# A change to a kernel

A Trainium2 kernel in Tile for eight cores. Each change is traced through the code before it is run; then its result is given, and at the end why.

## The inputs

From the reference program:

~~~python
D_MODEL = 2048
BATCH = 1
SEQ = 256
DEPTH = 1
CHUNK = 64
PLE_DIM = 256
EPS = 1e-6
GLA_HEADS = 4
GLA_DK = D_MODEL // (2 * GLA_HEADS)
GLA_DV = D_MODEL // GLA_HEADS
GLA_LOWRANK = 16
GLA_TAU = 16.0
DN_HEADS = 16
DN_DK = D_MODEL // DN_HEADS
DN_DV = D_MODEL // DN_HEADS
DN_CONV = 4
D_FF = 4 * D_MODEL
GLA_QK = GLA_HEADS * GLA_DK
GLA_V = GLA_HEADS * GLA_DV
DN_QK = DN_HEADS * DN_DK
DN_V = DN_HEADS * DN_DV
DN_QKV = 2 * DN_QK + DN_V
IN_SPLITS = (GLA_QK, GLA_QK, GLA_V, GLA_V, GLA_LOWRANK, DN_QKV, DN_V, DN_HEADS, DN_HEADS, D_MODEL, D_MODEL)
D_IN = 2 * GLA_QK + 2 * GLA_V + GLA_LOWRANK + DN_QKV + DN_V + 2 * DN_HEADS + 2 * D_MODEL
kernel_name = "hybrid_gla_gated_deltanet_block"
_first_inputs = setup_float32
~~~

## The kernel

This version passes the check below. Parts that the changes do not touch are left out, as marked.

~~~python
import numpy as np
import concourse.bass as bass
from concourse import mybir
A = mybir.AluOpType
AF = mybir.ActivationFunctionType
F32 = mybir.dt.float32
F16 = mybir.dt.float16
BF = mybir.dt.bfloat16
AX = ("core_a", "core_b", "hbm")
PAIR = ("core_a", "core_b")
GROUPS = [list(range(8))]
EPS = 1e-6
LIM = 40.0
C_GQ, C_GK, C_GV, C_GG, C_LR = 0, 1024, 2048, 4096, 6144
# ... lines 15 to 41 left out
    return np.concatenate(parts, axis=1).astype(np.float16)
# ... lines 43 to 48 left out
def _body(tc, nc, ins, outs, keep, work, wts, pacc, psm):
    V, S, G, T = nc.vector, nc.scalar, nc.gpsimd, nc.tensor
    def kt(shape, dt, name):
        return keep.tile(shape, dt, name=name)
    def wt(shape, dt, tag, bufs=None):
        return work.tile(shape, dt, name=tag, tag=tag, bufs=bufs)
    def wslot(shape):
        return wts.tile(shape, BF, name="w", tag="w")
    def big(shape, dt):
        return wts.tile(shape, dt, name="w", tag="w")
    def m2(shape, dt):
        return keep.tile(shape, dt, name="m2", tag="m2", bufs=6)
    def pa(shape=(128, 2, 256), dt=F32):
        return pacc.tile(list(shape), dt, name="acc", tag="acc")
    def ps(shape, dt=F32):
        return psm.tile(list(shape), dt, name="sm", tag="sm")
    S.preload_act_table_set("natural_log_exp_and_others")
    gall = [kt([8, 128], F32, f"gall{b}") for b in range(2)]
    landa = [kt([128, 8, 256], BF, f"landa{b}") for b in range(2)]
    landb = [kt([128, 8, 256], BF, f"landb{b}") for b in range(2)]
    mall = [t[:].bitcast(F16) for t in landa]
    yr = fall = landa
    a2 = a3 = landb
    s2 = [kt([8, 128], F32, f"s2{b}") for b in range(2)]
# ... lines 73 to 79 stand in the diff
        sem = next(sem_i)
        tot = 0
        for dst, src, pat, kind in items:
            tot += cc.remote_dma_broadcast_einops(dst[:], src, remote_sem=sem, **{kind: pat})
        return lambda: cc.wait_inc(sem, tot, acquire=[i[0][:] for i in items])
    x = ins["x"][0]
    xs = big([128, 2, 2048], BF)
    hT = big([128, 16, 256], F16)
# ... lines 88 to 91 left out
    S.dma_start(out=grow[:], in_=ins["g_mix"][0].rearrange("(k p) -> k p", p=128))
    glabr = kt([2, 128], BF, "glabr")
    S.dma_start(out=glabr[:], in_=ins["gla_b"][0].rearrange("(k p) -> k p", p=128))
    w2 = kt([16, 256], BF, "w2")
    S.dma_start(out=w2[:], in_=ins["gla_w2"][0])
    dtb = kt([128, 2], BF, "dtb")
    S.dma_start(out=dtb[:], in_=ins["dn_dt_bias"][0:1, :].to_broadcast([128, 2]))
    pid = nc.sync.partition_id()
    vpid = nc.vector.partition_id()
    id32 = kt([128, 128], F32, "id32")
    G.memset(id32[:], 0.0)
    G.affine_select(out=id32[:], in_=id32[:], compare_op=A.not_equal, fill=1.0, base=0, pattern=[[-1, 128]], channel_multiplier=1)
    id16 = kt([128, 128], F16, "id16")
    V.tensor_copy(id16[:], id32[:])
    idb = kt([128, 128], BF, "idb")
    V.tensor_copy(idb[:], id32[:])
    w_in = ins["w_in"][0]
    wtile = {}
    def wrows(ap):
# ... lines 111 to 117 stand in the diff
        t = kt(shape, dt, name)
        nc.sync.dma_start(out=t[:], in_=src)
        return t
    crow = kt([12, 256], BF, "crow")
    for part in range(3):
        nc.sync.dma_start(out=crow[part * 4:part * 4 + 4, :], in_=ins["dn_conv"][0][:, bass.ds(pid * 256 + part * 2048, 256)])
    load_w("dk", C_DQ + 2048)
    wsm = kt([128, 16, 48], BF, "wsm")
    nc.sync.dma_start(out=wsm[:, :, 0:16], in_=wrows(w_in[:, C_LR:C_LR + 16]))
    nc.sync.dma_start(out=wsm[:, :, 16:48], in_=wrows(w_in[:, C_DA:C_DA + 32]))
    alog = small([128, 2], "alog", ins["dn_a_log"][0:1, :].to_broadcast([128, 2]))
    load_w("dq", C_DQ)
# ... lines 130 to 139 stand in the diff
                      in_=ins["gla_norm"][0:1, bass.ds((pid % 2) * 256, 256)].rearrange("a (k p) -> (a k) p", p=128))
    nc.sync.dma_start(out=vrow[6:7, :], in_=ins["dn_norm"][0:1, :])
    nc.sync.dma_start(out=vrow[0:2, :], in_=ins["g_mlp"][0].rearrange("(k p) -> k p", p=128))
    nc.sync.dma_start(out=vrow[2:4, :], in_=ins["g_ple"][0].rearrange("(k p) -> k p", p=128))
    load_w("z", C_DZ)
    nrm = kt([128, 640], BF, "nrm")
    nc.sync.dma_start(out=nrm[:, 0:512], in_=ins["gla_norm"][0:1, :].to_broadcast([128, 512]))
    nc.sync.dma_start(out=nrm[:, 512:640], in_=ins["dn_norm"][0:1, :].to_broadcast([128, 128]))
    load_w("gb", C_GB)
    xo = small([128, 2, 256], "xo", x[:, bass.ds(pid * 256, 256)].rearrange("(b p) c -> p b c", p=128))
    load_w("gg", C_GG)
    pp = small([128, 2, 256], "pp", ins["p"][0, 0].rearrange("(b p) c -> p b c", p=128))
    wpj = small([128, 2, 256], "wpj", wrows(ins["w_ple_proj"][0]))
    load_w("ga", C_GA)
    gfb = small([128, 256], "gfb", ins["g_final"][:].rearrange("(a c) -> a c", a=1).to_broadcast([128, 256]))
    wo = wslot([128, 16, 256])
    nc.sync.dma_start(out=wo[:], in_=wrows(ins["w_out"][0]))
    wu = [wslot([128, 16, 256]) for _ in range(4)]
# ... lines 158 to 168 stand in the diff
    V.memset(ones32[:], 1.0)
    epsc = kt([128, 4], F32, "epsc")
    V.memset(epsc[:, 0:1], EPS)
    V.memset(epsc[:, 1:2], 1.0)
    V.memset(epsc[:, 2:3], -0.5 * float(np.log(128.0)))
    V.memset(epsc[:, 3:4], -0.5)
    eps_ap = epsc[:, 0:1]
# ... lines 176 to 184 left out
    for b in range(2):
# ... lines 186 to 190 left out
        for q in range(4):
# ... lines 192 to 195 left out
            hs = slice(b * 128, b * 128 + 128)
# ... lines 197 to 207 left out
    pcv = ps([128, 2, 12], BF)
    for t in range(2):
        T.transpose(pcv[:, t, :], crow[:, t * 128:(t + 1) * 128], idb[0:12, 0:12])
    V.tensor_scalar(cw[:, :, 0:4], pcv[:, :, 0:4], 0.5, None, A.mult)
    V.tensor_copy(cw[:, :, 4:8], pcv[:, :, 4:8])
    V.tensor_scalar(cw[:, :, 8:12], pcv[:, :, 8:12], 0.5, None, A.mult)
    pgb_ = ps([128, 2], BF)
# ... lines 215 to 221 stand in the diff
        return P.tile("mis", lambda: psm.tile(list(shape), dt, name="sm", tag="sm"))
    def wk_t(pool, shape, dt=F32):
        n = {"zc": 2, "cv": 2, "f4": 6, "hw": 4}[pool]
        return P.tile(pool, lambda: work.tile(list(shape), dt, name=pool, tag=pool, bufs=n))
    def mm(n, cnt=1, fp32=False):
        return cnt * max(n / 1950.0 * (4 if fp32 else 1), 0.02)
    def ac(n, ps_=False, ap=False):
# ... lines 229 to 235 stand in the diff
        for t in range(2):
            acc = acc_t([128, 256])
            res.append(acc)
            for k0 in range(0, 16, 2):
                def fn(t=t, acc=acc, k0=k0):
                    for k in range(k0, k0 + 2):
                        if rows:
                            T.matmul(acc()[:], hT[:, k, t * 128:(t + 1) * 128], w[:, k, :], start=(k == 0), stop=(k == 15))
                        else:
                            T.matmul(acc()[:], w[:, k, t * 128:(t + 1) * 128], hT[:, k, :], start=(k == 0), stop=(k == 15))
                P.op("T", mm(256, 2), fn, r=["hT"], w=[acc], at=AT_[name])
        return res
# ... lines 248 to 250 left out
        def fn(b=b):
            for k in range(16):
                T.matmul(psml()[:, b, :], hT[:, k, b * 128:(b + 1) * 128], wsm[:, k, :], start=(k == 0), stop=(k == 15))
        P.op("T", 0.35, fn, r=["hT"], w=[psml], at=AT_["sm"], boost=30)
    sm = kt([128, 2, 20], F32, "smp")
    def fn():
        V.tensor_copy(sm[:, :, 0:16], psml()[:, :, 0:16])
        V.tensor_copy(sm[:, :, 16:18], psml()[:, :, bass.ds(vpid * 2 + 16, 2)])
        V.tensor_copy(sm[:, :, 18:20], psml()[:, :, bass.ds(vpid * 2 + 32, 2)])
# ... lines 260 to 265 left out
    P.op("V", 0.07, lambda: V.tensor_tensor(av[:], sm[:, :, 16:18], dtb[:].unsqueeze(1).to_broadcast([128, 2, 2]), A.add), r=["sm"], w=["av"])
    P.op("V", 0.07, lambda: V.tensor_scalar(be[:], sm[:, :, 18:20], -LIM, None, A.max), r=["sm"], w=["be"])
# ... lines 268 to 271 left out
    P.op("V", 0.07, lambda: V.scalar_tensor_tensor(sp[:], av[:], 0.0, sp[:], A.max, A.add), r=["av"], w=["sp"])
    P.op("V", 0.07, lambda: V.scalar_tensor_tensor(gt[:], sp[:], -1.0, ea[:].unsqueeze(1).to_broadcast([128, 2, 2]), A.mult, A.mult), r=["sp", "ea"], w=["gt"])
# ... lines 274 to 277 left out
    def fn():
        T.matmul(pgc()[:, 0, :], U32[:, 0:128], gt[:, 0, :], start=True, stop=True)
        T.matmul(pgc()[:, 1, :], U32[:, 128:256], gt[:, 0, :], start=True, stop=False)
        T.matmul(pgc()[:, 1, :], U32[:, 0:128], gt[:, 1, :], start=False, stop=True)
    P.op("T", 0.3, fn, r=["gt"], w=[pgc], at=15.5)
    gcol = kt([128, 2, 2], F32, "gcol")
    P.op("V", 0.07, lambda: V.tensor_copy(gcol[:], pgc()[:]), r=[pgc], w=["gcol"])
    E16 = [[kt([128, 256 - 128 * b], F16, f"E{hd}{b}") for b in range(2)] for hd in range(2)]
    for hd in range(2):
        pgb = mis_t([128, 256])
        def fn(hd=hd, pgb=pgb):
            T.matmul(pgb()[:, 0:128], gt[:, 0, hd:hd + 1].to_broadcast([128, 128]), U32[:, 0:128], start=True, stop=True)
            T.matmul(pgb()[:, 128:256], gt[:, 0, hd:hd + 1].to_broadcast([128, 128]), U32[:, 128:256], start=True, stop=False)
            T.matmul(pgb()[:, 128:256], gt[:, 1, hd:hd + 1].to_broadcast([128, 128]), U32[:, 0:128], start=False, stop=True)
# ... lines 292 to 295 left out
            P.op("V", dv(W, ap=True), lambda d=d, W=W, pgb=pgb, b=b, hd=hd: V.tensor_scalar(d()[:, 0:W], pgb()[:, 128 * b:256], gcol[:, b, hd:hd + 1], 0.0, A.subtract, A.min), r=[pgb, "gcol"], w=[d])
            P.op("S", ac(W), lambda d=d, W=W: S.activation(d()[:, 0:W], d()[:, 0:W], AF.Exp), w=[d])
            P.op("G", 0.15 + W * 0.0019, lambda d=d, W=W, b=b, hd=hd: G.tensor_tensor(E16[hd][b][:], d()[:, 0:W], INCL[:, 0:W], A.mult), r=[d], w=[f"E{hd}{b}"], at=15.5)
    lrT = kt([16, 256], F16, "lrT")
    plr = mis_t([16, 256])
    def fn():
        for b in range(2):
            T.transpose(plr()[:, b * 128:(b + 1) * 128], sm[:, b, 0:16], id32[:])
    P.op("T", 0.35, fn, r=["sm"], w=[plr])
    P.op("V", 0.33, lambda: V.tensor_copy(lrT[:], plr()[:]), r=[plr], w=["lrT"])
# ... lines 306 to 309 left out
    qe = [wk_t("f4", [128, 256]) for t in range(2)]
# ... lines 311 to 315 left out
        P.op("V", dv(256, ap=True), lambda pf=pf, mn=mn, t=t: V.tensor_scalar(mn()[:], pf()[:], glab[:, t:t + 1], 0.0, A.add, A.min), r=[pf], w=[mn])
        P.op("S", ac(256), lambda lg=lg: S.activation(lg()[:], lg()[:], AF.Exp, scale=-1.0), w=[lg])
        P.op("S", ac(256, ap=True), lambda lg=lg: S.activation(lg()[:], lg()[:], AF.Ln, bias=one_ap), w=[lg, "ln"])
        P.op("V", 0.58, lambda lg=lg, mn=mn, t=t: V.tensor_tensor_scan(cum[:, t, :], mn()[:], lg()[:], 0.0, A.add, A.subtract), r=[lg, mn], w=[("cum", t)])
        def fn(t=t):
            V.tensor_scalar(refn[:, t, :, 0], mid[:, t, :, 31], -1.0 / 16, None, A.mult)
            V.tensor_scalar(refn[:, t, :, 1], mid[:, t, :, 31], 1.0 / 16, None, A.mult)
        P.op("V", 0.2, fn, r=[("cum", t)], w=[("refn", t)])
        def fn(t=t):
            for n in range(4):
                S.activation(qe[t]()[:, n * 64:(n + 1) * 64], cum[:, t, n * 64:(n + 1) * 64], AF.Exp, bias=refn[:, t, n, 0:1], scale=1.0 / 16)
        P.op("S", 0.96, fn, r=[("cum", t), ("refn", t)], w=[qe[t]])
    def conv(acc, part):
        zc = [wk_t("zc", [128, 260]) for t in range(2)]
        c = [wk_t("cv", [128, 256]) for t in range(2)]
        for t in range(2):
            def fn(t=t):
                V.memset(zc[t]()[:, 0:3], 0.0)
# ... lines 334 to 337 left out
                P.op("V", dv(256, ap=True), lambda t=t, tap=tap: V.scalar_tensor_tensor(c[t]()[:], zc[t]()[:, tap:tap + 256], cw[:, t, part * 4 + tap:part * 4 + tap + 1], c[t]()[:], A.mult, A.add), r=[zc[t]], w=[c[t]])
# ... lines 339 to 346 left out
    for hd in range(2):
        e = wk_t("f4", [128, 256])
        c = ck[hd]
        P.op("V", dv(256, True), lambda e=e, c=c: V.tensor_scalar(e()[:], c()[:], -LIM, None, A.max), r=[c], w=[e])
# ... lines 351 to 353 left out
        P.op("V", dv(256), lambda e=e, c=c, hd=hd: V.tensor_tensor(kf[:, hd, :], c()[:], e()[:], A.mult), r=[e, c], w=[("kf", hd)])
# ... lines 355 to 357 left out
        def fn(pks=pks, ksq=ksq):
            for b in range(2):
                T.matmul(pks()[:, b:b + 1], ksq()[:, b * 128:(b + 1) * 128], onesb[:, 0:1], start=True, stop=True)
# ... lines 361 to 363 left out
        P.op("V", 0.07, lambda hd=hd: V.tensor_tensor(wk[:, :, hd], rk[:, :, hd], be[:, :, hd], A.mult), r=[("rk", hd), "be"], w=[("wk", hd)])
        P.op("V", 0.07, lambda hd=hd: V.tensor_scalar(nrk[:, :, hd], rk[:, :, hd], -1.0, None, A.mult), r=[("rk", hd)], w=[("nrk", hd)])
        pbw = mis_t([128, 256])
        def fn(pbw=pbw, hd=hd):
            for b in range(2):
                T.matmul(pbw()[:, b * 128:(b + 1) * 128], wk[:, b, hd:hd + 1].to_broadcast([128, 128]), id16[:], start=True, stop=True)
        P.op("T", mm(128, 2), fn, r=[("wk", hd)], w=[pbw])
        P.op("V", dv(256), lambda pbw=pbw, hd=hd: V.tensor_tensor(kb[:, hd, :], kf[:, hd, :], pbw()[:], A.mult), r=[pbw, ("kf", hd)], w=[("kb", hd)])
# ... lines 372 to 375 left out
            P.op("V", dv(W, ap=True), lambda pk=pk, b=b, hd=hd, W=W: V.scalar_tensor_tensor(NT[b][:, hd, :], pk()[:, 0:W], nrk[:, b, hd:hd + 1], E16[hd][b][:], A.mult, A.mult), r=[pk, ("nrk", hd), f"E{hd}{b}"], w=[(f"NT{b}", hd)])
# ... lines 377 to 383 left out
        def fn():
            for hd in range(2):
                T.matmul(p()[:, hd, 0, :], l0(hd), r0_(hd), start=True, stop=True)
                T.matmul(p()[:, hd, 1, :], l1(hd), r1_(hd), start=True, stop=True)
# ... lines 388 to 394 left out
        Pm, X = sol_t("P", b, 2), sol_t("X", b, 2)
        P.op("V", dv(256, True), lambda Pm=Pm, b=b: V.tensor_tensor(Pm()[:, :, 1, :], NT[b][:, :, 0:128], BD16.unsqueeze(1).to_broadcast([128, 2, 128]), A.mult), r=[f"NT{b}"], w=[(Pm, 1)])
        pt = mis_t([128, 2, 128], F16)
        def fn(pt=pt, Pm=Pm):
            for hd in range(2):
                T.transpose(pt()[:, hd, :], Pm()[:, hd, 1, :], id16[:])
# ... lines 401 to 403 left out
            P.op("G", 0.62, lambda b=b, l=l: G.tensor_tensor(OFFT[b][l][:], NT[b][:, :, 0:128], OFFM[l].unsqueeze(1).to_broadcast([128, 2, 128]), A.mult), r=[f"NT{b}"], w=[f"off{b}{l}"])
        P.op("V", dv(512, True), lambda Pm=Pm, X=X: V.tensor_tensor(X()[:], Pm()[:], I4, A.add), r=[Pm], w=[X])
# ... lines 406 to 417 left out
                P.op("V", dv(512), lambda X2=X2, X=X, px=px: V.tensor_tensor(X2()[:], px()[:], X()[:], A.add), r=[px, X], w=[X2])
                st[b][1] = X2
    for l in range(3):
        for b in range(2):
            X = st[b][1]
            py = mis_t([128, 2, 128])
            def fn(py=py, X=X, b=b, l=l):
                for hd in range(2):
                    T.matmul(py()[:, hd, :], OFFT[b][l][:, hd, :], X()[:, hd, 0, :], start=True, stop=True)
            P.op("T", mm(128, 2), fn, r=[X, f"off{b}{l}"], w=[py])
            Y = wk_t("hw", [128, 2, 128], F16)
# ... lines 429 to 432 left out
                P.op("V", dv(512), lambda X2=X2, X=X, px=px: V.tensor_tensor(X2()[:], px()[:], X()[:], A.add), r=[px, X], w=[X2])
                st[b][1] = X2
            else:
                px = mis_t([128, 2, 128])
                def fn(px=px, Y=Y, X=X):
                    for hd in range(2):
                        T.matmul(px()[:, hd, :], Y()[:, hd, :], X()[:, hd, 1, :], start=True, stop=True)
                P.op("T", mm(128, 2), fn, r=[X, Y], w=[px])
                XI = kt([128, 2, 128], F16, f"XI{b}")
                P.op("V", dv(256), lambda XI=XI, px=px, X=X: V.tensor_tensor(XI[:], px()[:], X()[:, :, 1, :], A.add), r=[px, X], w=[f"XI{b}"])
# ... lines 443 to 446 left out
        P.op("V", dv(256), lambda: V.scalar_tensor_tensor(out[:, t, :], e()[:], 1.0, c()[:], A.add, A.mult), r=[e, c], w=[(key, t)])
# ... lines 448 to 452 left out
    for hd in range(2):
# ... lines 454 to 459 left out
            P.op("V", dv(W, ap=True), lambda pq=pq, b=b, hd=hd, W=W: V.scalar_tensor_tensor(PT[b][:, hd, :], pq()[:, 0:W], rk[:, b, hd:hd + 1], E16[hd][b][:], A.mult, A.mult), r=[pq, ("rk", hd), f"E{hd}{b}"], w=[(f"PT{b}", hd)])
# ... lines 461 to 464 left out
    for hd in range(2):
        silu2(cv_[hd], vf, "vf", hd)
        pvr = mis_t([128, 2, 128], F16)
        def fn(hd=hd, pvr=pvr):
            for b in range(2):
                T.transpose(pvr()[:, b, :], vf[:, hd, b * 128:(b + 1) * 128], id16[:])
# ... lines 471 to 474 left out
    vcol = kt([128, 7], F32, "vcol")
    P.op("T", 0.03, lambda: T.transpose(pv()[:], vrow[:], idb[0:7, 0:7]), w=[pv], at=34.0)
    P.op("V", 0.07, lambda: V.tensor_copy(vcol[:], pv()[:]), r=[pv], w=["vcol"])
    gmlp, gple, glan, dnn = vcol[:, 0:2], vcol[:, 2:4], vcol[:, 4:6], vcol[:, 6:7]
    gmx = kt([128, 2], F32, "gmx")
    nn = kt([128, 3], F32, "nn")
    P.op("V", 0.75, lambda: V.tensor_reduce(gmx[:, 0:1], nrm[:], axis=mybir.AxisListType.X, op=A.max, apply_absolute_value=True), w=["gmx"], at=37.0)
    def fn():
        V.tensor_scalar(gmx[:, 0:1], gmx[:, 0:1], 1e-30, None, A.max)
        V.reciprocal(gmx[:, 1:2], gmx[:, 0:1])
# ... lines 485 to 499 stand in the diff
        for t in range(2):
            ke = wk_t("f4", [128, 256])
            P.op("S", ac(W, ap=True), lambda ke=ke, n=n, t=t, W=W: S.activation(ke()[:, 0:W], cum[:, t, 0:W], AF.Exp, bias=refn[:, t, n, 1:2], scale=-1.0 / 16), r=[("cum", t), ("refn", t)], w=[ke])
            P.op("V", dv(W), lambda ke=ke, n=n, t=t, W=W: V.tensor_tensor(kin[n][:, t, :], ke()[:, 0:W], gks[:, t, 0:W], A.mult), r=[ke, ("gks", t)], w=[(f"kin{n}", t)])
    agv = proj("gv", rows=True)
    gv = kt([128, 2, 256], F16, "gv")
    for b in range(2):
# ... lines 507 to 513 left out
            def fn(psc=psc, n=n, b=b, r=r):
                for t in range(2):
                    T.matmul(psc()[0:r, :], kin[n][:, t, b * 128:b * 128 + r], qin[:, t, n * 64:(n + 1) * 64], start=(t == 0), stop=(t == 1))
# ... lines 517 to 520 left out
                P.op("V", 0.14, lambda psc=psc, n=n, b=b, r=r: V.tensor_tensor(AT[0:r, b, n * 64:(n + 1) * 64], psc()[0:r, :], U32[0:r, (n % 2) * 64:(n % 2) * 64 + 64], A.mult), r=[psc], w=[("AT", n)])
# ... lines 522 to 525 left out
    for h in range(2):
        hs = slice(h * 128, h * 128 + 128)
        pog = mis_t([128, 2, 128])
        def fn(pog=pog, h=h, hs=hs):
            for t in range(2):
                for b in range(h + 1):
                    T.matmul(pog()[:, t, :], gv[:, b, t * 128:(t + 1) * 128], AT[:, b, hs], start=(b == 0), stop=(b == h))
# ... lines 533 to 537 left out
        def fn(pgs=pgs, gsq=gsq):
            for t in range(2):
                T.matmul(pgs()[:], onesb[:, 0:1], gsq()[:, t, :], start=(t == 0), stop=(t == 1))
# ... lines 541 to 556 left out
        def fn():
            for hd in range(2):
                T.matmul(out()[:, hd, :], l(hd), r_(hd), start=True, stop=True)
# ... lines 560 to 567 left out
    for h in range(2):
        hs = slice(h * 128, h * 128 + 128)
        pod = mis_t([128, 2, 128])
        def fn(pod=pod, h=h, hs=hs):
            for hd in range(2):
                T.matmul(pod()[:, hd, :], vn[0][:, hd, :], PT[0][:, hd, hs], start=True, stop=(h == 0))
                if h:
                    T.matmul(pod()[:, hd, :], vn[1][:, hd, :], PT[1][:, hd, :], start=False, stop=True)
# ... lines 576 to 580 left out
        def fn(pn=pn, osq=osq, hs=hs):
            for hd in range(2):
                T.matmul(pn()[:, hd:hd + 1], osq()[:, hd, :], onesb[:, 0:1], start=True, stop=False)
                T.matmul(pn()[:, hd:hd + 1], qsq[:, hd, hs], onesb[:, 0:1], start=False, stop=True)
# ... lines 585 to 589 left out
        def fn(prd=prd, rd=rd):
            for hd in range(2):
                T.matmul(prd()[:, hd, :], rd[:, hd:hd + 1].to_broadcast([128, 128]), id32[:], start=True, stop=True)
        P.op("T", 0.53, fn, r=[f"rd{h}"], w=[prd])
        P.op("V", dv(256, ap=True), lambda prd=prd, hs=hs: V.scalar_tensor_tensor(od[:, :, hs], od[:, :, hs], nn[:, 2:3], prd()[:], A.mult, A.mult), r=[prd, "nn"], w=[("od", h)])
    mx = [kt([128, 2, 128], F16, f"mx{h}") for h in range(2)]
    for h in range(2):
        hs = slice(h * 128, h * 128 + 128)
        terms = []
        for sname, gname, o, ok in (("z", "gb", od, "od"), ("gg", "ga", og, "og")):
            accs = []
            for name in (sname, gname):
                acc = acc_t([128, 2, 128])
                accs.append(acc)
                w = wtile[name]
                for t in range(2):
                    for k0 in range(0, 16, 4):
# ... lines 607 to 616 stand in the diff
            P.op("S", ac(256, True), lambda e1=e1, p=accs[1]: S.activation(e1()[:], p()[:], AF.Tanh, scale=0.5), r=[accs[1], "ln"], w=[e1])
# ... lines 618 to 765 stand in the diff
        self.pool, self.make, self.obj, self.left, self.live = pool, make, None, 0, False
    def __call__(self):
        if self.obj is None:
            self.obj = self.make()
        return self.obj
class _Op:
    pass
class _Plan:
    def __init__(self, caps):
        self.caps, self.ops, self.seen = dict(caps), [], {}
    def tile(self, pool, make):
        return _Tile(pool, make)
    def op(self, eng, dur, fn, r=(), w=(), at=0.0, boost=0.0, after=0.0):
        o = _Op()
        o.eng, o.dur, o.fn, o.at, o.boost, o.after = eng, dur, fn, at, boost, after
        o.preds, o.succs, o.tiles = set(), set(), set()
        for keys, wr in ((r, False), (w, True)):
            for k in keys:
                base, sub = k if isinstance(k, tuple) else (k, None)
                if isinstance(base, _Tile):
                    o.tiles.add(base)
                hist = self.seen.setdefault(base, [])
                for p, psub, pw in hist:
                    if p is not o and (wr or pw) and (sub is None or psub is None or sub == psub):
                        o.preds.add(p)
                hist.append((o, sub, wr))
        for t in o.tiles:
            t.left += 1
        for p in o.preds:
            p.succs.add(o)
        o.idx = len(self.ops)
        self.ops.append(o)
        return o
    def lat(self, p, o):
        return p.after + ((0.0 if p.eng == "T" else 0.08) if p.eng == o.eng else 0.14)
    def run(self, start):
# ... lines 802 to 806 left out
        for o in self.ops:
            o.wait, o.rt = len(o.preds), o.at
# ... lines 809 to 855 left out
~~~

## The check

Each version is built for the chip and then run in the instruction-level simulator with its race detector on. The run must end, and the outputs must be finite and agree with the reference within bounds. A version can fail by a data race, a semaphore race, a deadlock, NaN or inf, wrong values, a read of memory that it has not written, or a refusal by the build. The simulator fills memory that was never written with NaN and refuses most reads of bytes that still belong to an earlier tile. Tile gives a tile its slot at its first write; tiles of one tag take their slots in the order in which the code first writes them, while other ready work may be reordered; a deadlock over slots is found when the kernel is built.

## Change 1, to the kernel above

~~~diff
--- before.py
+++ after.py
@@ -73,7 +73,7 @@
     s3 = [kt([8, 128], F32, f"s3{b}") for b in range(2)]
     fsa = [kt([128, 8, 1], F32, f"fsa{b}") for b in range(2)]
     outs_all = [t[:] for l in (gall, landa, landb, s2, s3, fsa) for t in l]
-    ctx = tc.collective(replica_groups=GROUPS, shared_outs=outs_all, sems=12)
+    ctx = tc.collective(replica_groups=GROUPS, shared_outs=outs_all, sems=19)
     cc = ctx.__enter__()
     sem_i = iter(cc.sems)
     def send(*items, **kw):
@@ -111,7 +111,7 @@
         return ap.rearrange("(k p) c -> p k c", p=128)
     def load_w(name, base, hd=False):
         t = wslot([128, 16, 256])
-        off = (pid // 2) * 256 + base if hd else pid * 256 + base
+        off = (pid // 2) * 256 + (pid % 2) * 1024 + base if hd else pid * 256 + base
         nc.sync.dma_start(out=t[:], in_=wrows(w_in[:, bass.ds(off, 256)]))
         wtile[name] = t
     def small(shape, name, src, dt=BF, dst=None):
@@ -130,10 +130,9 @@
     ctab = nc.inline_tensor(_const_table())
     c16 = small([128, 768], "c16", ctab[:, :], F16)
     load_w("dv", C_DQ + 4096)
-    load_w("gk", C_GK, True)
+    load_w("g", C_GQ, True)
     seltab = nc.inline_tensor(np.array([[1.0 if r // 2 == c // 2 else 0.0 for r in range(8)] for c in range(8)], np.float32), name="seltab")
     selc = small([8, 1], "selc", seltab[bass.ds(pid, 1), :].rearrange("a b -> b a"), F32)
-    load_w("gq", C_GQ, True)
     load_w("gv", C_GV)
     vrow = kt([7, 128], BF, "vrow")
     nc.sync.dma_start(out=vrow[4:6, :],
@@ -158,11 +157,10 @@
     for q in range(4):
         nc.sync.dma_start(out=wu[q][:], in_=wrows(ins["w_up"][0][:, q * 256:(q + 1) * 256]))
     wd = [wslot([128, 8, 512]) for _ in range(4)]
-    late = []
-    for q in range(4):
-        late.append(nc.sync.dma_start(out=wd[q][:], in_=wrows(ins["w_down"][0][:, q * 512:(q + 1) * 512])))
     wg = wslot([128, 16, 256])
-    late.append(nc.sync.dma_start(out=wg[:], in_=wrows(ins["w_ple_gate"][0])))
+    late = [(wd[q][:], wrows(ins["w_down"][0][:, q * 512:(q + 1) * 512])) for q in range(4)]
+    late.append((wg[:], wrows(ins["w_ple_gate"][0])))
+    nc.sync.dma_start(out=late[0][0], in_=late[0][1])
     onesb = kt([128, 128], BF, "onesb")
     V.memset(onesb[:], 1.0)
     ones32 = kt([8, 128], F32, "ones32")
@@ -215,7 +213,7 @@
     T.transpose(pgb_[:], glabr[:], idb[0:2, 0:2])
     glab = kt([128, 2], F32, "glab")
     V.tensor_copy(glab[:], pgb_[:])
-    P = _Plan({"acc": 4, "mis": 4, "zc": 2, "cv": 2, "f4": 6, "hw": 4})
+    P = _Plan({"acc": 4, "mis": 4, "zc": 2, "cv": 2, "f4": 6, "hw": 4, "mm": 3})
     def acc_t(shape):
         return P.tile("acc", lambda: pacc.tile(list(shape), F32, name="acc", tag="acc"))
     def mis_t(shape, dt=F32):
@@ -229,7 +227,7 @@
         return (0.05 if ps_ else 0.10) + n * 0.00083 + (0.1 if ap else 0)
     def dv(n, fast=False, ap=False):
         return 0.07 + n * (0.00052 if fast else 0.00104) + (0.06 if ap else 0)
-    AT_ = {"dk": 8.3, "sm": 10.0, "dq": 13.7, "dv": 18.5, "gk": 21.7, "gq": 25.0, "gv": 28.3, "z": 31.5, "gb": 35.0, "gg": 38.5, "ga": 42.0}
+    AT_ = {"dk": 8.3, "sm": 10.0, "dq": 13.7, "dv": 18.5, "g": 21.7, "gv": 25.0, "z": 28.5, "gb": 32.0, "gg": 35.5, "ga": 39.0}
     def proj(name, hs=None, rows=False):
         w = wtile[name]
         res = []
@@ -485,15 +483,18 @@
         V.tensor_scalar(nn[:, 0:2], glan, gmx[:, 1:2], 0.25, A.mult, A.mult)
         V.tensor_scalar(nn[:, 2:3], dnn, gmx[:, 1:2], 0.25, A.mult, A.mult)
     P.op("V", 0.6, fn, r=["vcol", "gmx"], w=["nn"])
-    agk = proj("gk")
-    gks = m2([128, 2, 256], F32)
-    V.memset(gks[:, 0, 0:1], 0.0)
+    ag = proj("g")
+    g16 = kt([128, 2, 256], F16, "g16")
     for t in range(2):
-        P.op("S", ac(256, True), lambda t=t: S.copy(gks[:, t, :], agk[t]()[:]), r=[agk[t]], w=[("gks", t)])
-    agq = proj("gq")
+        P.op("S", ac(256, True), lambda t=t: S.copy(g16[:, t, :], ag[t]()[:]), r=[ag[t]], w=[("g16", t)])
+    qkl = [landa[1][:].bitcast(F16), landb[1][:].bitcast(F16)]
+    P.op("G", 0.3, lambda: send(*[(qkl[t], g16[:, t, :], "R p f -> S p R f", "repeat") for t in range(2)])(), r=["g16"], w=["qkl", "send"], after=7.0)
+    vq = (vpid // 2) * 2
     qin = kt([128, 2, 256], BF, "qin")
+    gks = kt([128, 2, 256], F16, "gks")
     for t in range(2):
-        P.op("V", dv(256), lambda t=t: V.scalar_tensor_tensor(qin[:, t, :], agq[t]()[:], 1.0 / 16, qe[t]()[:], A.mult, A.mult), r=[agq[t], qe[t]], w=[("qin", t)])
+        P.op("V", dv(256), lambda t=t: V.scalar_tensor_tensor(qin[:, t, :], qkl[t][:, bass.ds(vq, 1), :].rearrange("p o f -> p (o f)"), 1.0 / 16, qe[t]()[:], A.mult, A.mult), r=["qkl", qe[t]], w=[("qin", t)])
+        P.op("V", 0.2, lambda t=t: V.tensor_copy(gks[:, t, :], qkl[t][:, bass.ds(vq + 1, 1), :].rearrange("p o f -> p (o f)")), r=["qkl"], w=[("gks", t)])
     kin = [kt([128, 2, 64 * (n + 1)], BF, f"kin{n}") for n in range(4)]
     for n in range(4):
         W = 64 * (n + 1)
@@ -607,10 +608,9 @@
                         def fn(acc=acc, w=w, t=t, k0=k0, hs=hs):
                             for k in range(k0, k0 + 4):
                                 T.matmul(acc()[:, t, :], w[:, k, t * 128:(t + 1) * 128], hT[:, k, hs], start=(k == 0), stop=(k == 15))
-                        P.op("T", mm(128, 4), fn, r=["hT"], w=[acc], at=AT_[name], boost=6 - 6 * h)
+                        P.op("T", mm(128, 4), fn, r=["hT"], w=[acc], at=AT_[name], boost=0)
             e2, e1 = wk_t("f4", [128, 2, 128]), wk_t("f4", [128, 2, 128])
             m_ = P.tile("mm", lambda: work.tile([128, 2, 128], F32, name="mm", tag="mm", bufs=3))
-            P.caps["mm"] = 3
             P.op("S", ac(256, True), lambda e2=e2, p=accs[0]: S.activation(e2()[:], p()[:], AF.Tanh, scale=0.5), r=[accs[0], "ln"], w=[e2])
             P.op("V", dv(256), lambda e2=e2, p=accs[0], m_=m_: V.scalar_tensor_tensor(m_()[:], e2()[:], 1.0, p()[:], A.add, A.mult), r=[e2, accs[0]], w=[m_])
             P.op("V", dv(256), lambda m_=m_, o=o, hs=hs: V.tensor_tensor(m_()[:], m_()[:], o[:, :, hs], A.mult), r=[(ok, h)], w=[m_])
@@ -618,148 +618,184 @@
             P.op("V", dv(256), lambda e1=e1, m_=m_: V.scalar_tensor_tensor(m_()[:], e1()[:], 1.0, m_()[:], A.add, A.mult), r=[e1], w=[m_])
             terms.append(m_)
         P.op("V", dv(256), lambda a=terms[0], b=terms[1], h=h: V.tensor_tensor(mx[h][:], a()[:], b()[:], A.add), r=terms, w=[f"mx{h}"])
-        P.op("G", 0.1, lambda h=h: send((mall[h], mx[h][:].rearrange("p t s -> p (t s)"), "R p f -> S p R f", "repeat"))(), r=[f"mx{h}"], w=["send"], boost=10 - 10 * h)
-    with tc.manual_schedule(engines={T.engine, S.engine, V.engine, G.engine}):
-        P.run({"T": 10.9, "S": 12.0, "V": 11.8, "G": 8.0})
-    pxo = ps([128, 2, 256], BF)
+        P.op("G", 0.1, lambda h=h: send((mall[h], mx[h][:].rearrange("p t s -> p (t s)"), "R p f -> S p R f", "repeat"))(), r=[f"mx{h}"], w=["send"], boost=5 - 5 * h)
+    xoT = kt([128, 2, 256], BF, "xoT")
+    xog = m2([128, 2, 256], F32)
+    V.memset(xog[:, 0, 0:1], 0.0)
+    gg2 = kt([128, 2], F32, "gg2")
+    P.op("V", 0.07, lambda: V.tensor_scalar(gg2[:], gmlp, gmx[:, 0:1], None, A.mult), r=["vcol", "nn"], w=["gg2"])
     for t in range(2):
-        for b in range(2):
-            T.transpose(pxo[:, t, b * 128:(b + 1) * 128], xo[:, b, t * 128:(t + 1) * 128], idb[:])
-    xoT = kt([128, 2, 256], BF, "xoT")
-    V.tensor_copy(xoT[:], pxo[:])
+        px = mis_t([128, 256], BF)
+        def fn(t=t, px=px):
+            for b in range(2):
+                T.transpose(px()[:, b * 128:(b + 1) * 128], xo[:, b, t * 128:(t + 1) * 128], idb[:])
+        P.op("T", mm(128, 2), fn, w=[px], at=44.0)
+        P.op("S", ac(256, True), lambda t=t, px=px: S.copy(xoT[:, t, :], px()[:]), r=[px], w=[("xoT", t)])
+        P.op("V", 0.2, lambda t=t: V.tensor_scalar(xog[:, t, :], xoT[:, t, :], gmlp[:, t:t + 1], None, A.mult), r=[("xoT", t), "vcol"], w=[("xog", t)])
     ppT = kt([128, 2, 256], BF, "ppT")
-    ppp = ps([128, 2, 256], BF)
     for t in range(2):
-        for b in range(2):
-            T.transpose(ppp[:, t, b * 128:(b + 1) * 128], pp[:, b, t * 128:(t + 1) * 128], idb[:])
-    V.tensor_copy(ppT[:], ppp[:])
-    ppj = ps([128, 2, 256])
+        px = mis_t([128, 256], BF)
+        def fn(t=t, px=px):
+            for b in range(2):
+                T.transpose(px()[:, b * 128:(b + 1) * 128], pp[:, b, t * 128:(t + 1) * 128], idb[:])
+        P.op("T", mm(128, 2), fn, w=[px], at=48.0)
+        P.op("S", ac(256, True), lambda t=t, px=px: S.copy(ppT[:, t, :], px()[:]), r=[px], w=[("ppT", t)])
+    prj = m2([128, 2, 256], F32)
+    prg_ = m2([128, 2, 256], F32)
+    V.memset(prj[:, 0, 0:1], 0.0)
+    V.memset(prg_[:, 0, 0:1], 0.0)
     for b in range(2):
-        for k in range(2):
-            T.matmul(ppj[:, b, :], ppT[:, k, b * 128:(b + 1) * 128], wpj[:, k, :], start=(k == 0), stop=(k == 1))
-    prj_ = m2([128, 2, 256], F32)
-    V.tensor_scalar(prj_[:], ppj[:], 0.5, None, A.mult)
+        px = mis_t([128, 256])
+        def fn(b=b, px=px):
+            for k in range(2):
+                T.matmul(px()[:], ppT[:, k, b * 128:(b + 1) * 128], wpj[:, k, :], start=(k == 0), stop=(k == 1))
+        P.op("T", mm(256, 2), fn, r=["ppT"], w=[px], at=52.0)
+        P.op("S", ac(256, True), lambda b=b, px=px: S.activation(prj[:, b, :], px()[:], AF.Copy, scale=0.5), r=[px], w=[("prj", b)])
+        P.op("G", 0.75, lambda b=b: G.tensor_tensor(prg_[:, b, :], prj[:, b, :], gfb[:], A.mult), r=[("prj", b)], w=[("prg", b)], at=75.0)
     x2 = m2([128, 2, 256], F32)
+    x2g = m2([128, 2, 256], F32)
     x3 = m2([128, 2, 256], F32)
+    x4 = [kt([128, 256], F32, f"x4{b}") for b in range(2)]
     r2 = [kt([128, 128], F32, f"r2{h}") for h in range(2)]
-    def gather_rows(xt, gcol_, hs, dst, dsum, label):
-        pay = kt([128, 2, 128], BF, "pay" + label)
+    paid = {}
+    def gather_rows(src, cols, add, akey, hs, dst, dsum, nm, h, dkey):
+        pay = kt([128, 2, 128], BF, f"pay{nm}{h}")
         for t in range(2):
-            p_ = S.activation(pay[:, t, :], xt[:, t, hs], AF.Copy, scale=gcol_[:, t:t + 1])
-        sq = wt([128, 2, 128], BF, "csqh")
-        V.tensor_tensor(sq[:], xt[:, :, hs], xt[:, :, hs], A.mult)
-        pss = ps([1, 128])
-        for t in range(2):
-            T.matmul(pss[:], onesb[:, 0:1], sq[:, t, :], start=(t == 0), stop=(t == 1))
-        ssr = kt([1, 128], F32, "ssr" + label)
-        V.tensor_copy(ssr[:], pss[:])
-        send((dst, pay[:].rearrange("p t s -> p (t s)"), "R p f -> S p R f", "repeat"),
-             (dsum, ssr[:], "R p f -> S (R p) f", "repeat"))()
-        return p_
+            def fn(t=t):
+                paid[nm, h] = V.scalar_tensor_tensor(pay[:, t, :], src()[:, t, :], cols[:, t:t + 1], add[:, t, hs], A.mult, A.add)
+            P.op("V", dv(128, ap=True), fn, r=[src, akey], w=[(f"pay{nm}{h}", t)], boost=3)
+        P.op("G", 0.1, lambda: send((dst, pay[:].rearrange("p t s -> p (t s)"), "R p f -> S p R f", "repeat"))(), r=[f"pay{nm}{h}"], w=[dkey, "send"], after=2.3)
+    def sum_rows(xt, xkey, hs, dsum, nm, h, dkey):
+        sq = wk_t("hw", [128, 2, 128], BF)
+        P.op("S", ac(256), lambda: S.activation(sq()[:], xt[:, :, hs], AF.Square), r=[xkey], w=[sq])
+        pss = mis_t([1, 128])
+        def fn():
+            for t in range(2):
+                T.matmul(pss()[:], onesb[:, 0:1], sq()[:, t, :], start=(t == 0), stop=(t == 1))
+        P.op("T", mm(128, 2), fn, r=[sq], w=[pss])
+        ssr = kt([1, 128], F32, f"ssr{nm}{h}")
+        P.op("V", 0.2, lambda: V.tensor_copy(ssr[:], pss()[:]), r=[pss], w=[f"ssr{nm}{h}"])
+        P.op("G", 0.1, lambda: send((dsum, ssr[:], "R p f -> S (R p) f", "repeat"))(), r=[f"ssr{nm}{h}"], w=[dkey, "send"], after=2.0)
     for h in range(2):
         hs = slice(h * 128, h * 128 + 128)
-        pw = pa((128, 2, 128))
+        pw = acc_t([128, 2, 128])
         for t in range(2):
-            for k in range(16):
-                T.matmul(pw[:, t, :], wo[:, k, t * 128:(t + 1) * 128], mall[h][:, k // 2, (k % 2) * 128:(k % 2) * 128 + 128], start=(k == 0), stop=(k == 15))
-        V.scalar_tensor_tensor(x2[:, :, hs], pw[:], gmx[:, 0:1], xoT[:, :, hs], A.mult, A.add)
-        p_ = gather_rows(x2, gmlp, hs, a2[h], s2[h], f"2{h}")
-    for d_ in late[1:]:
-        tc.add_manual_dep(d_.ins, p_.ins.name, mybir.DependencyInfo(mybir.DependencyClass.Sync, mybir.DependencyReason.DATA), reason="exchange first")
-    u = [wt([128, 8, 128], BF, "cv") for h in range(2)]
+            for k0 in range(0, 16, 4):
+                def fn(t=t, k0=k0, pw=pw, h=h):
+                    for k in range(k0, k0 + 4):
+                        T.matmul(pw()[:, t, :], wo[:, k, t * 128:(t + 1) * 128], mall[h][:, k // 2, (k % 2) * 128:(k % 2) * 128 + 128], start=(k == 0), stop=(k == 15))
+                P.op("T", mm(128, 4), fn, r=[f"mall{h}"], w=[pw])
+        gather_rows(pw, gg2, xog, "xog", hs, a2[h], s2[h], "b", h, f"a2{h}")
+        P.op("V", dv(256, ap=True), lambda hs=hs, pw=pw: V.scalar_tensor_tensor(x2[:, :, hs], pw()[:], gmx[:, 0:1], xoT[:, :, hs], A.mult, A.add), r=[pw, "xoT", "gg2", "kin2", "kin3"], w=[("x2", h)])
+        sum_rows(x2, ("x2", h), hs, s2[h], "b", h, f"s2{h}")
+        for t in range(2):
+            P.op("V", 0.2, lambda t=t, hs=hs: V.tensor_scalar(x2g[:, t, hs], x2[:, t, hs], gple[:, t:t + 1], None, A.mult), r=[("x2", h), "mx1"], w=[("x2g", h)], boost=-20)
+    for i, (dst, src) in enumerate(late[1:]):
+        def fn(dst=dst, src=src):
+            d_ = nc.sync.dma_start(out=dst, in_=src)
+            tc.add_manual_dep(d_.ins, paid["b", 1].ins.name, mybir.DependencyInfo(mybir.DependencyClass.Sync, mybir.DependencyReason.DATA), reason="exchange first")
+        P.op("P", 0.5, fn, r=["payb1"], w=["SP", f"wd{i + 1}"], after=5.0 + 3.2 * i)
+    u = [wt([128, 8, 128], BF, "u") for h in range(2)]
     yp_ = big([128, 2, 8, 256], BF)
-    def up(h):
-        prc = ps([128, 1])
-        T.matmul(prc[:], s2[h][:], ones32[:, 0:1], start=True, stop=True)
+    for h in range(2):
+        prc = mis_t([128, 1])
         r2c = kt([128, 1], F32, f"r2c{h}")
-        V.tensor_scalar(r2c[:], prc[:], 1.0 / 2048, EPS, A.mult, A.add)
-        G.tensor_tensor(r2c[:], r2c[:], epsc[:, 3:4], A.pow)
+        P.op("T", 0.05, lambda h=h, prc=prc: T.matmul(prc()[:], s2[h][:], ones32[:, 0:1], start=True, stop=True), r=[f"s2{h}"], w=[prc])
+        P.op("V", 0.07, lambda r2c=r2c, prc=prc: V.tensor_scalar(r2c[:], prc()[:], 1.0 / 2048, EPS, A.mult, A.add), r=[prc], w=[f"r2c{h}"])
+        P.op("G", 0.5, lambda r2c=r2c: G.tensor_tensor(r2c[:], r2c[:], epsc[:, 3:4], A.pow), w=[f"r2c{h}"])
+        pr2 = mis_t([128, 128])
+        P.op("T", 0.27, lambda r2c=r2c, pr2=pr2: T.matmul(pr2()[:], r2c[:].to_broadcast([128, 128]), id32[:], start=True, stop=True), r=[f"r2c{h}"], w=[pr2])
+        P.op("V", 0.2, lambda h=h, pr2=pr2: V.tensor_copy(r2[h][:], pr2()[:]), r=[pr2], w=[f"r2{h}"])
         for m in range(4):
-            pu = pa((128, 2, 128))
+            pu = acc_t([128, 2, 128])
             for t in range(2):
-                for k in range(16):
-                    T.matmul(pu[:, t, :], wu[m][:, k, t * 128:(t + 1) * 128], a2[h][:, k // 2, (k % 2) * 128:(k % 2) * 128 + 128], start=(k == 0), stop=(k == 15))
-            if m == 0:
-                pr2 = ps([128, 128])
-                T.matmul(pr2[:], r2c[:].to_broadcast([128, 128]), id32[:], start=True, stop=True)
-                V.tensor_copy(r2[h][:], pr2[:])
-            tr = wt([128, 2, 128], F32, "h1", 3)
-            V.scalar_tensor_tensor(tr[:], pu[:], 0.0, r2[h][:].unsqueeze(1).to_broadcast([128, 2, 128]), A.max, A.mult)
-            S.activation(u[h][:, m * 2:m * 2 + 2, :], tr[:], AF.Square)
-    up(0)
-    up(1)
-    prj, x3r = prj_, m2([128, 2, 256], F32)
-    x4 = m2([128, 2, 256], F32)
-    def down(h, ms):
-        for m in ms:
-            py = pa((128, 4, 128))
-            for j in range(4):
-                for k in range(8):
-                    T.matmul(py[:, j, :], wd[m][:, k, j * 128:(j + 1) * 128], u[h][:, k, :], start=(k == 0), stop=(k == 7))
-            for j in range(2):
-                dst = yp_[:, h, m * 2 + j, :].rearrange("p (t s) -> p t s", t=2)
-                if j == 0:
-                    V.tensor_copy(dst, py[:, 0:2, :])
-                else:
-                    S.copy(dst, py[:, 2:4, :])
-    def send_y(h):
-        send((yr[h], yp_[:, h, :, :], "R p S f -> S p R f", "rearrange"))()
-    def reduce_y(h):
+                for k0 in range(0, 16, 4):
+                    def fn(t=t, k0=k0, pu=pu, h=h, m=m):
+                        for k in range(k0, k0 + 4):
+                            T.matmul(pu()[:, t, :], wu[m][:, k, t * 128:(t + 1) * 128], a2[h][:, k // 2, (k % 2) * 128:(k % 2) * 128 + 128], start=(k == 0), stop=(k == 15))
+                    P.op("T", mm(128, 4), fn, r=[f"a2{h}"], w=[pu])
+            tr = P.tile("mm", lambda: work.tile([128, 2, 128], F32, name="mm", tag="mm", bufs=3))
+            P.op("V", dv(256), lambda tr=tr, pu=pu, h=h: V.scalar_tensor_tensor(tr()[:], pu()[:], 0.0, r2[h][:].unsqueeze(1).to_broadcast([128, 2, 128]), A.max, A.mult), r=[pu, f"r2{h}"], w=[tr])
+            P.op("S", ac(256), lambda tr=tr, h=h, m=m: S.activation(u[h][:, m * 2:m * 2 + 2, :], tr()[:], AF.Square), r=[tr], w=[(f"u{h}", m)])
+    for h in range(2):
+        for d in range(8):
+            py = acc_t([128, 2, 128])
+            for t in range(2):
+                for k0 in range(0, 8, 4):
+                    def fn(t=t, k0=k0, py=py, h=h, d=d):
+                        c = (d % 2) * 256 + t * 128
+                        for k in range(k0, k0 + 4):
+                            T.matmul(py()[:, t, :], wd[d // 2][:, k, c:c + 128], u[h][:, k, :], start=(k == 0), stop=(k == 7))
+                    P.op("T", mm(128, 4), fn, r=[f"u{h}", f"wd{d // 2}"], w=[py])
+            def fn(py=py, h=h, d=d):
+                dst = yp_[:, h, d, :].rearrange("p (t s) -> p t s", t=2)
+                V.tensor_copy(dst, py()[:]) if d % 2 else S.copy(dst, py()[:])
+            P.op("V" if d % 2 else "S", dv(256) if d % 2 else ac(256, True), fn, r=[py], w=[(f"yp{h}", d)])
+        P.op("G", 0.1, lambda h=h: send((yr[h], yp_[:, h, :, :], "R p S f -> S p R f", "rearrange"))(), r=[f"yp{h}"], w=[f"yr{h}", "send"], after=2.2)
+    x3r = [kt([128, 256], F32, f"x3r{b}") for b in range(2)]
+    x3g = [kt([128, 256], F32, f"x3g{b}") for b in range(2)]
+    ot_ = big([128, 2, 2048], BF)
+    for h in range(2):
         hs = slice(h * 128, h * 128 + 128)
-        psum = ps([128, 2, 128])
-        for r in range(8):
-            T.matmul(psum[:].rearrange("p t s -> p (t s)"), idb[:], yr[h][:, r, :], start=(r == 0), stop=(r == 7))
-        V.tensor_tensor(x3[:, :, hs], psum[:], x2[:, :, hs], A.add)
-        gather_rows(x3, gple, hs, a3[h], s3[h], f"3{h}")
-        px3 = ps([128, 256])
-        for t in range(2):
-            T.transpose(px3[:, t * 128:(t + 1) * 128], x3[:, t, hs], id32[:])
-        V.tensor_tensor(x3r[:, h, :], px3[:], prj[:, h, :], A.add)
-    def side(b):
-        pr3 = ps([128, 1])
-        T.matmul(pr3[:], s3[b][:], ones32[:, 0:1], start=True, stop=True)
-        r3 = kt([128, 1], F32, f"r3{b}")
-        V.tensor_scalar(r3[:], pr3[:], 4.0 / 2048, 4.0 * EPS, A.mult, A.add)
-        G.tensor_tensor(r3[:], r3[:], epsc[:, 3:4], A.pow)
-        pgt = pa((128, 256))
-        for k in range(16):
-            T.matmul(pgt[:], a3[b][:, k // 2, (k % 2) * 128:(k % 2) * 128 + 128], wg[:, k, :], start=(k == 0), stop=(k == 15))
-        e = wt([128, 256], F32, "h1", 3)
-        S.activation(e[:], pgt[:], AF.Tanh, scale=r3[:])
-        V.tensor_tensor(e[:], e[:], prj[:, b, :], A.mult)
-        V.tensor_tensor(x4[:, b, :], e[:], x3r[:, b, :], A.add)
-        fin = kt([128, 256], BF, f"fin{b}")
-        fss = kt([128, 1], F32, f"fss{b}")
-        V.tensor_tensor(fin[:], x4[:, b, :], gfb[:], A.mult)
-        fj = wt([128, 256], F32, "h1", 3)
-        S.activation(fj[:], x4[:, b, :], AF.Square, accum_out=fss[:])
-        send((fall[b], fin[:], "R p f -> S p R f", "repeat"), (fsa[b], fss[:], "R p f -> S p R f", "repeat"))()
-    ot_ = big([128, 2, 2048], BF)
-    def final(b):
-        r4 = kt([128, 1], F32, f"r4{b}")
-        V.tensor_reduce(r4[:], fsa[b][:].rearrange("p r o -> p (r o)"), axis=mybir.AxisListType.X, op=A.add)
-        V.tensor_scalar(r4[:], r4[:], 1.0 / 2048, EPS, A.mult, A.add)
-        G.tensor_tensor(r4[:], r4[:], epsc[:, 3:4], A.pow)
-        ot = ot_[:, b, :]
-        for q in range(2):
-            src = fall[b][:, q * 4:q * 4 + 4, :].rearrange("p r c -> p (r c)")
-            dst = ot[:, q * 1024:(q + 1) * 1024]
+        py = mis_t([128, 2, 128])
+        def fn(h=h, py=py):
+            for r in range(8):
+                T.matmul(py()[:].rearrange("p t s -> p (t s)"), idb[:], yr[h][:, r, :], start=(r == 0), stop=(r == 7))
+        P.op("T", mm(256, 8), fn, r=[f"yr{h}"], w=[py], boost=5)
+        gather_rows(py, gple, x2g, ("x2g", h), hs, a3[h], s3[h], "c", h, f"a3{h}")
+        P.op("V", dv(256), lambda hs=hs, py=py: V.tensor_tensor(x3[:, :, hs], py()[:], x2[:, :, hs], A.add), r=[py, ("x2", h)], w=[("x3", h)])
+        sum_rows(x3, ("x3", h), hs, s3[h], "c", h, f"s3{h}")
+        px = mis_t([128, 256])
+        def fn(hs=hs, px=px):
+            for t in range(2):
+                T.transpose(px()[:, t * 128:(t + 1) * 128], x3[:, t, hs], id32[:])
+        P.op("T", 0.37, fn, r=[("x3", h)], w=[px])
+        P.op("V", dv(256), lambda h=h, px=px: V.tensor_tensor(x3r[h][:], px()[:], prj[:, h, :], A.add), r=[px, ("prj", h)], w=[f"x3r{h}"])
+        P.op("V", dv(256), lambda h=h: V.tensor_tensor(x3g[h][:], x3r[h][:], gfb[:], A.mult), r=[f"x3r{h}"], w=[f"x3g{h}"])
+        pr3 = mis_t([128, 1])
+        r3 = kt([128, 1], F32, f"r3{h}")
+        P.op("T", 0.05, lambda h=h, pr3=pr3: T.matmul(pr3()[:], s3[h][:], ones32[:, 0:1], start=True, stop=True), r=[f"s3{h}"], w=[pr3])
+        P.op("V", 0.07, lambda r3=r3, pr3=pr3: V.tensor_scalar(r3[:], pr3()[:], 4.0 / 2048, 4.0 * EPS, A.mult, A.add), r=[pr3], w=[f"r3{h}"])
+        P.op("G", 0.5, lambda r3=r3: G.tensor_tensor(r3[:], r3[:], epsc[:, 3:4], A.pow), w=[f"r3{h}"])
+        pgt = acc_t([128, 256])
+        for k0 in range(0, 16, 2):
+            def fn(h=h, pgt=pgt, k0=k0):
+                for k in range(k0, k0 + 2):
+                    T.matmul(pgt()[:], a3[h][:, k // 2, (k % 2) * 128:(k % 2) * 128 + 128], wg[:, k, :], start=(k == 0), stop=(k == 15))
+            P.op("T", mm(256, 2), fn, r=[f"a3{h}", "wd4"], w=[pgt])
+        e = wk_t("f4", [128, 256])
+        P.op("S", 0.36, lambda e=e, pgt=pgt, r3=r3: S.activation(e()[:], pgt()[:], AF.Tanh, scale=r3[:]), r=[pgt, f"r3{h}"], w=[e])
+        if h:
+            dum = kt([128, 1], F32, "dum")
+            P.op("S", 1.4, lambda: S.activation(dum[:], epsc[:, 1:2], AF.Ln), r=[e], w=["dum"], boost=-2)
+        fin = kt([128, 256], BF, f"fin{h}")
+        fss = kt([128, 1], F32, f"fss{h}")
+        f1, f2 = wk_t("f4", [128, 256]), wk_t("f4", [128, 256])
+        P.op("V", dv(256), lambda e=e, f1=f1, h=h: V.tensor_tensor(f1()[:], e()[:], prg_[:, h, :], A.mult), r=[e, ("prg", h)], w=[f1], boost=3)
+        P.op("V", dv(256), lambda fin=fin, f1=f1, h=h: V.tensor_tensor(fin[:], f1()[:], x3g[h][:], A.add), r=[f1, f"x3g{h}"], w=[f"fin{h}"], boost=3)
+        P.op("G", 0.1, lambda fin=fin, h=h: send((fall[h], fin[:], "R p f -> S p R f", "repeat"))(), r=[f"fin{h}"], w=[f"fall{h}", "send"], after=2.3)
+        P.op("V", dv(256), lambda e=e, f2=f2, h=h: V.tensor_tensor(f2()[:], e()[:], prj[:, h, :], A.mult), r=[e, ("prj", h)], w=[f2])
+        P.op("V", dv(256), lambda f2=f2, h=h: V.tensor_tensor(x4[h][:], f2()[:], x3r[h][:], A.add), r=[f2, f"x3r{h}"], w=[f"x4{h}"])
+        P.op("V", 0.4, lambda f2=f2, h=h, fss=fss: V.scalar_tensor_tensor(f2()[:], x4[h][:], 1.0, x4[h][:], A.mult, A.mult, accum_out=fss[:]), r=[f"x4{h}"], w=[f2, f"fss{h}"])
+        P.op("G", 0.1, lambda fss=fss, h=h: send((fsa[h], fss[:], "R p f -> S p R f", "repeat"))(), r=[f"fss{h}"], w=[f"fsa{h}", "send"], after=2.0)
+        r4 = kt([128, 1], F32, f"r4{h}")
+        P.op("V", 0.08, lambda r4=r4, h=h: V.tensor_reduce(r4[:], fsa[h][:].rearrange("p r o -> p (r o)"), axis=mybir.AxisListType.X, op=A.add), r=[f"fsa{h}"], w=[f"r4{h}"])
+        if h:
+            P.op("S", 0.19, lambda r4=r4: S.activation(r4[:], r4[:], AF.Ln, bias=eps_ap, scale=1.0 / 2048), r=["dum"], w=[f"r4{h}"])
+            P.op("S", 0.1, lambda r4=r4: S.activation(r4[:], r4[:], AF.Exp, scale=-0.5), w=[f"r4{h}"])
+        else:
+            P.op("V", 0.07, lambda r4=r4: V.tensor_scalar(r4[:], r4[:], 1.0 / 2048, EPS, A.mult, A.add), w=[f"r4{h}"])
+            P.op("G", 0.5, lambda r4=r4: G.tensor_tensor(r4[:], r4[:], epsc[:, 3:4], A.pow), w=[f"r4{h}"])
+        for q, (c0, c1) in enumerate(((0, 6), (6, 8))):
+            src = fall[h][:, c0:c1, :].rearrange("p r c -> p (r c)")
+            dst = ot_[:, h, c0 * 256:c1 * 256]
             if q == 0:
-                V.tensor_scalar(dst, src, r4[:], None, A.mult)
+                P.op("V", 0.5, lambda dst=dst, src=src, r4=r4: V.tensor_scalar(dst, src, r4[:], None, A.mult), r=[f"r4{h}", f"fall{h}"], w=[("ot", (h, q))])
             else:
-                S.activation(dst, src, AF.Copy, scale=r4[:])
-            nc.sync.dma_start(out=outs[0][0, b * 128:(b + 1) * 128, q * 1024:(q + 1) * 1024], in_=dst)
-    down(0, range(4))
-    send_y(0)
-    down(1, range(2))
-    reduce_y(0)
-    down(1, range(2, 4))
-    send_y(1)
-    side(0)
-    reduce_y(1)
-    side(1)
-    final(0)
-    final(1)
+                P.op("S", 0.6, lambda dst=dst, src=src, r4=r4: S.activation(dst, src, AF.Copy, scale=r4[:]), r=[f"r4{h}", f"fall{h}"], w=[("ot", (h, q))])
+            P.op("P", 0.6, lambda dst=dst, h=h, c0=c0, c1=c1: nc.sync.dma_start(out=outs[0][0, h * 128:(h + 1) * 128, c0 * 256:c1 * 256], in_=dst), r=[("ot", (h, q))], w=["SP"])
+    with tc.manual_schedule(engines={T.engine, S.engine, V.engine, G.engine, nc.sync.engine}):
+        P.run({"T": 10.9, "S": 12.0, "V": 11.8, "G": 8.0, "P": 20.0})
     ctx.__exit__(None, None, None)
 class _Tile:
     def __init__(self, pool, make):
~~~

### Trace

1. The diff in order.
- `sems=19`: semaphores of the collective.
- `load_w`: head offset gains `(pid % 2) * 1024`.
- `gk` and `gq` merge into `g`, removing one `w` slot.
- `late` holds (dst, src) pairs; only the first DMA is issued at once. `wg`'s slot is now requested before those DMAs.
- `_Plan` gains `"mm": 3`; `AT_` is retimed.
- `g16`, `qkl` (views of `landa[1]`, `landb[1]`), a new exchange, and fp16 `gks`.
- Gate boosts become 0; the `mall` send's boost becomes `5 - 5 * h`.
- The whole tail moves into plan ops: `xog`, `gg2`, `prg_`, `x2g`, `x3g`, split sends, per-half `x4`, and a "P" engine for `nc.sync`.

2. Semaphores. `send` takes `next(sem_i)` once per call. The old calls shown are mall 2, a2 with s2 2, yr 2, a3 with s3 2, fall with fsa 2: 10 of 12. The `gall` exchange lies in omitted lines; two sends there would give 12. The new calls are qkl 1, mall 2, a2 2, s2 2, yr 2, a3 2, s3 2, fall 2, fsa 2: 17. With the same two, 19. The constant moves by 7, exactly as the calls do.

3. The `g` projection. For pid 0 the offset is 0 (Q, head 0); for pid 1 it is 1024 (K, head 0); for pid 7 it is 3*256+1024 = 1792 (K, head 3). `vq = (vpid // 2) * 2` picks the even sender for q, and `vq + 1` picks the odd one for k. The pattern `"R p f -> S p R f"` lands sender R at index R of dimension 1. Pid 7 reads 6 and 7. The values match the old `gq` and `gk`.

4. Can a peer's `mall[1]` overwrite `qkl[0]`, both being `landa[1]`, while this core still reads it? Every send writes the plan key "send", so the sends stay in program order on G, and each call also traces its `wait_inc` through `send(...)()`. The mall 1 send follows a wait for mall 0 from all cores. A core's mall 0 needs `mx0`, which needs the first half of `og`, hence AT for n = 0 and 1, hence `kin0`, `kin1` and both halves of `qin` and `gks`. All four reads of `qkl` therefore precede that core's mall 0. The suspicion closes on `w=["send"]` and the `mx0` chain.

5. The later landing reuses, intended order. `a3[0]` follows yr 0 from all cores, which follows each core's reads of `a2[0]` for `u[0]`. `fall[0]` follows a3 0 from all, which follows each core's `yr[0]` matmul. `yr[0]` over `mall[0]` needs a2 0 from all, and each core sends that after its `pw` has read `mall[0]`. The chain holds, provided each reader really waits for its own landing.

6. Which plan key carries each landing?
- `qkl`: `w=["qkl", "send"]`, read through `r=["qkl", qe[t]]`.
- a2: `gather_rows` writes `dkey = a2{h}`, read by the up matmuls through `r=[f"a2{h}"]`.
- s2 and s3: `dkey`, read by the `prc` and `pr3` matmuls.
- yr: `w=[f"yr{h}", "send"]`, read by `py`.
- fall and fsa: written and read by name.
- mall: the send is `r=[f"mx{h}"], w=["send"], boost=5 - 5 * h`, while its reader is `P.op("T", mm(128, 4), fn, r=[f"mall{h}"], w=[pw])`.

No printed op writes `mall0` or `mall1`. An omitted earlier op could not stand for this send, since the send itself is printed whole.

7. Does `_Plan.op` give the `pw` matmuls the edge some other way? Predecessors come only from `hist = self.seen.setdefault(base, [])` per key. For the first `mall0` op the list is empty; later `mall0` ops see only reads, and `(wr or pw)` is false. The `pw` tile links them only to each other. The reader does not name "send". So the first `pw` op has `o.wait = len(o.preds)` = 0 and `o.rt = o.at` = 0.0. The printed bytes of `mall` are named only in the lambdas, which the plan does not inspect.

8. Does the old order survive? In the old code the `pw` loops stood after `P.run`, so every mall send and wait was already traced. Now they are plan ops, inside `tc.manual_schedule`, with T among the engines. The body of `run` is left out, so the exact position of a `pw` op is not printed. What is printed is that it is ready from the start on T, which begins at 10.9. For h = 0 it competes with ops gated by `at` (13.7, 18.5, 21.7, up to 52.0) and with long dependent chains on V and S. `acc` has 4 slots; a held `pw` is released by `pay`, which needs `gg2` and `xog`, not the exchange. T must idle for the `mx` chains, and nothing makes it keep `pw` back through such a gap.

9. Can Tile repair this? It derives waits from the traced order. A matmul traced before the `wait_inc` that acquires `mall[0]` is a reader ahead of a writer, so Tile makes the wait follow the matmul, the reverse of what is needed. `mall[0]` is `landa[0]` in fp16. The new qkl exchange writes only `landa[1]` and `landb[1]`; no printed line writes `landa[0]` before the mall 0 exchange. The matmul for k = 0 then takes `mall[0][:, 0, 0:128]`, bytes that nobody has written. For h = 1 the same hole reads qkl data in `landa[1]`.

10. Which symptom comes first? The early read meets unwritten memory at the moment it executes. A remote core's mall write to the same bytes may also be unordered with it; such a data race would arise when the write arrives, after the early read. NaN in `pw` would then spread through `pay` and `x2`.

11. Remaining places. `m2` has 6 buffers; the printed new requests are `xog`, `prj`, `prg_`, `x2`, `x2g`, `x3`: six. `prg_` and `prj` are SBUF, so G's multiply keeps clear of PSUM, from which the Trainium skill bars GpSimd. `x3` uses `x2`, `x3g` uses `x3r`, and `r4` uses `fsa`, each with its key. The P ops write "SP", so the sync DMAs keep order, and `paid["b", 1]` is set before they run through `r=["payb1"]`. The matmuls on `wd` and `wg` name `wd1` to `wd4`; `wd0` has its DMA traced before the plan.

12. Forecast. The missing `mall{h}` key is the one fault found. It lets the output projection run before its landing buffer is filled. The first consequence expected is a read of `landa[0]` before anything has written it; a data race on the same bytes, or NaN downstream, ranks next.

Verdict before the run: it reads memory that it has not written, or goes out of bounds (chance of passing: 5 in 100).

### Result

The version read memory that it had not written, or went out of bounds.

~~~text
concourse.bass_interp.WorkerFailure: Worker process crashed during simulation: 1 (exit code 1), 2 (exit code 1), 3 (exit code 1), 4 (exit code 1), 5 (exit code 1), 6 (exit code 1), 7 (exit code 1), 8 (exit code 1)
Worker 1 raised RuntimeError: Attempt to read data for sbuf tensor landa1_113 (id: 9) accessed memory that's uninitialized
(The other workers' errors are in this exception's `raised`, and on stderr.)
~~~

## Why change 1 failed

Another version passed the same check. Against the failing version:

~~~diff
--- before.py
+++ after.py
@@ -618,7 +618,7 @@
             P.op("V", dv(256), lambda e1=e1, m_=m_: V.scalar_tensor_tensor(m_()[:], e1()[:], 1.0, m_()[:], A.add, A.mult), r=[e1], w=[m_])
             terms.append(m_)
         P.op("V", dv(256), lambda a=terms[0], b=terms[1], h=h: V.tensor_tensor(mx[h][:], a()[:], b()[:], A.add), r=terms, w=[f"mx{h}"])
-        P.op("G", 0.1, lambda h=h: send((mall[h], mx[h][:].rearrange("p t s -> p (t s)"), "R p f -> S p R f", "repeat"))(), r=[f"mx{h}"], w=["send"], boost=5 - 5 * h)
+        P.op("G", 0.1, lambda h=h: send((mall[h], mx[h][:].rearrange("p t s -> p (t s)"), "R p f -> S p R f", "repeat"))(), r=[f"mx{h}"], w=[f"mall{h}", "send"], boost=5 - 5 * h, after=2.5)
     xoT = kt([128, 2, 256], BF, "xoT")
     xog = m2([128, 2, 256], F32)
     V.memset(xog[:, 0, 0:1], 0.0)
@@ -808,7 +808,7 @@
     pass
 class _Plan:
     def __init__(self, caps):
-        self.caps, self.ops, self.seen = dict(caps), [], {}
+        self.caps, self.ops, self.seen, self.known = dict(caps), [], {}, {"hT", "wd0"}
     def tile(self, pool, make):
         return _Tile(pool, make)
     def op(self, eng, dur, fn, r=(), w=(), at=0.0, boost=0.0, after=0.0):
@@ -820,6 +820,8 @@
                 base, sub = k if isinstance(k, tuple) else (k, None)
                 if isinstance(base, _Tile):
                     o.tiles.add(base)
+                if not wr and not isinstance(base, _Tile) and base not in self.seen and base not in self.known:
+                    raise KeyError(base)
                 hist = self.seen.setdefault(base, [])
                 for p, psub, pw in hist:
                     if p is not o and (wr or pw) and (sub is None or psub is None or sub == psub):
~~~

The deciding rule is in the code: `_Plan.op` orders two ops only through shared keys. The `pw` matmuls say `r=[f"mall{h}"]`, but the send that fills `mall[h]` says only `w=["send"]`. `seen` has no writer of that key, so the first `pw` op of each half has no predecessor and may be emitted on T before the send. By a settled fact, this kernel's `cc.wait_inc` executes nothing; it holds later accesses of the acquired buffers. A matmul traced earlier is not held.

The message names `landa1`. Its printed readers go through `mall[1]`, `qkl[0]`, `yr[1]` and `fall[1]`, and only `mall1` lacks a writer key. Likely the h = 1 matmul read it before even the qkl exchange landed; the body of `run` is left out.

In the passing kernel the matmuls stood after `P.run`, so they were traced later.

The repair `w=[f"mall{h}", "send"]` supplies the edge and cures the fault; `after=2.5` only models latency. The `known` set and `raise KeyError(base)` cure nothing, but reject a later unmatched key.

A chip would be harmed: nothing holds the matmul, so it multiplies whatever bytes lie there.

The trace in hindsight. Steps 6 and 7 decided it: no writer of `mall{h}`.
Step 4, "The mall 1 send follows a wait for mall 0 from all cores": false; `cc.wait_inc` here holds later accesses of `mall[0]`, not the engine, so its closing argument fails. The passing run shows no race there.
Step 8, "released by `pay`, which needs `gg2` and `xog`": incomplete; the `x2` op also reads `pw` and needs `kin2` and `kin3`.
Step 9, "Tile makes the wait follow the matmul": no wait executes. Step 9, "For h = 1 the same hole reads qkl data": the message has `landa1` uninitialized.
Step 12, "a read of `landa[0]`": worker 1 names `landa1`.
Steps 2 and 8 lean on left-out lines. The pass settles the 19 semaphores. Step 10's data race is not shown: the run stopped at the read.

To carry over. When code moves from after a hand-built plan into it, check for every read key that some op declares it as written, unless its data is written before the plan (here `hT` and `wd0`), since the plan does not look inside the lambdas and a landing wait does not hold accesses traced earlier.
